# A change to a kernel

A Trainium2 kernel in Tile. Each change is traced through the code before it is run; then its result is given, and at the end why.

## The inputs

From the reference program:

~~~python
D_MODEL = 1024
BATCH = 1
SEQ = 512
DEPTH = 1
CHUNK = 64
HEAD_DIM = 64
N_HEADS_SB = 4
N_HEADS_CH = 8
CONV_CH = 256
CONV_WIDTH = 3
N_PREV_CHUNKS = 8
BAND = (N_PREV_CHUNKS + 1) * CHUNK
REL_CLIP = 128
Q_BLOCK = 128
D_SB = N_HEADS_SB * HEAD_DIM
D_CH = N_HEADS_CH * HEAD_DIM
D_MIX = D_SB + D_CH + CONV_CH
D_IN = 3 * D_SB + 3 * D_CH + 3 * CONV_CH
N_OUT_GROUPS = D_MIX // HEAD_DIM
D_FF = ((8 * D_MODEL // 3 + 255) // 256) * 256
EPS = 1e-6
CONV_CH_2 = D_MODEL
CONV_WIDTH_2 = 31
N_Q_HEADS = 16
N_KV_HEADS = 2
GROUP = N_Q_HEADS // N_KV_HEADS
ATTN_W = N_Q_HEADS * HEAD_DIM
KV_W = N_KV_HEADS * HEAD_DIM
WINDOW = 128
BLOCK = 128
ROPE_THETA = 10000.0
PEER_HEADS = 8
N_KEYS = 128
N_EXPERTS = N_KEYS * N_KEYS
PEER_DKEY = 256
PEER_DHALF = PEER_DKEY // 2
PEER_TOPK = 16
PEER_CHUNK = 128
IN_COLS = 2 * CONV_CH_2 + ATTN_W + 2 * KV_W + 2 * D_MODEL
NEG = -1e30
_drawn_inputs = setup_inputs
def setup_inputs(seed=0):
    out = dict(first_inputs(seed))
    for name, value in second_inputs(seed + 1).items():
        if name != "x":
            out[name + "_2"] = value
    return out
def setup_inputs(seed=0):
    import zlib
    import numpy as np
    out = dict(_drawn_inputs(seed))
    spreads = {}
    factors = {'q_norm_w': 4.404,
     'k_norm_w': 5.506,
     'out_norm_w': 3.567,
     'ffn_norm_w': 4.873,
     'norm1_g_2': 8.0,
     'b_in_2': 8.0,
     'conv_b_2': 64.0,
     'conv_ln_g_2': 64.0,
     'conv_ln_b_2': 64.0,
     'attn_sinks_2': 200.0,
     'norm2_g_2': 64.0,
     'final_g_2': 23.037}
    for name, (base, spread) in spreads.items():
        noise = np.random.default_rng([zlib.crc32(name.encode()), seed]).standard_normal(out[name].shape)
        drawn = base * np.exp(spread * noise) if base else spread * noise
        out[name] = __import__('jax').numpy.asarray(drawn.astype(out[name].dtype))
    for name, factor in factors.items():
        out[name] = (out[name] * factor).astype(out[name].dtype)
    return out
~~~

## The kernel

This version passes the check below. Parts that the changes do not touch are left out, as marked.

~~~python
import math
from itertools import chain
from contextlib import ExitStack
import numpy as np
import concourse.bass as bass
import concourse.tile as tile
from concourse import mybir
F32 = mybir.dt.float32
F32R = mybir.dt.float32r
BF16 = mybir.dt.bfloat16
I32 = mybir.dt.int32
U32 = mybir.dt.uint32
AF = mybir.ActivationFunctionType
ALU = mybir.AluOpType
AX = mybir.AxisListType
PSUM = bass.MemoryType.PSUM
DRAM = bass.MemoryType.DRAM
P = 128
T = 512
D = 1024
KT = 8
NB = 4
EPS = 1e-6
NEG = -1e30
NFF = 22
NOCT = 16
TBB = 5
TUNE = dict(l1=5, sb=2, l2=5, z1=3.5, zk=0.0, w1=3.0, s1=6.0, sk=0.003, p1=3.0, stag=1.0, s2=4.0, p2=2.8, r1=2.5, r2=5.0,
            o2=3.0, cv=1.0, cg=1.7, g=3.0, gy=6.0)
SEQ1 = "v012a3gggggg"
GSP = (2, 4, 6, 8)
CVG = (1, 3, 5)
PRE1 = ((0, 3, 4, 1, 2), (6, 5), (7,))
TC = 16
NTC = T // TC
NRES = 2
VORD = list(range(NOCT - 1, NOCT - 1 - NRES, -1)) + list(range(NOCT - NRES))
PAR = {}
_n = 0
for _name, _w in (("attn_norm", 8), ("out_norm", 8), ("ffn_norm", 8), ("qn", 1), ("kn", 1), ("cw1", 6),
                  ("norm1", 8), ("b_in", 42), ("cw2", 248), ("cb2", 8), ("ln_g", 8), ("ln_b", 8),
                  ("norm2", 8), ("final", 8), ("inv", 1), ("sinks", 16), ("bv", 128), ("rbc", 8)):
    PAR[_name] = (_n, _w)
    _n += _w
NPAR = _n
U_GLU = 24 + 8 + 66
NU_BASE = U_GLU + 42 + 24 + 16
class Merge:
    def __init__(self, **width):
        self.t = 0.0
        self.width = width
        self.active = []
        self.queue = {k: [] for k in width}
    def spawn(self, lane, gen):
        self.queue[lane].append(gen)
        self.fill(lane)
    def fill(self, lane):
        while self.queue[lane] and sum(e[2] == lane for e in self.active) < self.width[lane]:
            self.active.append([self.t, self.queue[lane].pop(0), lane])
    def side(self, lanes=None):
        s = min((e for e in self.active if lanes is None or e[2] in lanes), key=lambda e: e[0])
        self.t = max(self.t, s[0])
        try:
            cost, gap = next(s[1])
        except StopIteration:
            self.active.remove(s)
            self.fill(s[2])
            return
        self.t += cost
        s[0] = self.t + gap
    def drain(self, lanes):
        while any(e[2] in lanes for e in self.active):
            self.side()
    def run(self, gen):
        out = []
        def top():
            out.append((yield from gen))
        for cost in top():
            if isinstance(cost, tuple):
                self.drain(cost)
                continue
            if callable(cost):
                while not cost():
                    self.side()
                continue
            self.t += cost
            while self.active and min(e[0] for e in self.active) <= self.t:
                self.side()
        return out[0]
def body(tc, a, upto=None, auto=False):
    nc = tc.nc
    V, S, G, PE = nc.vector, nc.scalar, nc.gpsimd, nc.tensor
    with ExitStack() as ctx:
        if not auto:
            ctx.enter_context(tc.manual_schedule())
        def mkpool(stack, name, **k):
            return stack.enter_context(tc.tile_pool(name=name, bufs=1, **k))
        cst = mkpool(ctx, "cst")
        wp = mkpool(ctx, "wp")
        hx = mkpool(ctx, "hx")
        ap = mkpool(ctx, "ap")
        def slot(name, dt=F32):
            return ap.tile([P, KT, T], dt, tag="slot", name=name, bufs=2)
        dr = mkpool(ctx, "dr", space=DRAM)
        preload = lambda i: nc.scalar.preload_act_table_set(i)
        xT = cst.tile([P, KT, T], F32, name="xT")
        x_in = a["x_t"].rearrange("p (k t) -> p k t", k=KT)
        par = cst.tile([P, NPAR], F32, name="par")
        nc.scalar.dma_start(par, a["par"])
        nc.sync.dma_start(xT[:, 0:2], x_in[:, 0:2])
        def pc(name, i=0, n=1):
            c = PAR[name][0] + i
            return par[:, c:c + n]
        ones = cst.tile([P, P], F32, name="ones")
        V.memset(ones, 1.0)
        nones = cst.tile([P, P], F32, name="nones")
        V.memset(nones, -1.0)
        half = cst.tile([P, 64], F32, name="half")
        V.memset(half, -0.5)
        ident = cst.tile([P, P], F32, name="ident")
        G.affine_select(ident, ones, pattern=[[1, P]], base=0, channel_multiplier=-1,
                        compare_op=ALU.is_equal, fill=0.0)
        ntri = cst.tile([P, P], F32, name="ntri")
        G.affine_select(ntri, nones, pattern=[[-1, P]], base=0, channel_multiplier=1,
                        compare_op=ALU.is_ge, fill=0.0)
        AHEAD = 2
        NU = NU_BASE + 256
# ... lines 128 to 130 left out
        def src(i):
            if i < NU_BASE:
                return a["w"], i // 2
            i -= NU_BASE
            return (a["u"], i // 2) if i < 128 else (a["v"], (i - 128) // 2)
        def feed(upto_unit):
            upto_unit = min(upto_unit, NU)
            while st["split"] < upto_unit:
                i = st["split"]
                while st["dma"] < min(i + 3, NU):
                    j = st["dma"]
                    t, n = src(j)
                    raws[j // 2] = wp.tile([P, 2, D], F32, tag="raw", name=f"raw{j}", bufs=2)
                    pr_ = t[n].rearrange("p (u c) -> p u c", u=2)
                    if j == 0:
                        for e in range(2):
                            nc.sync.dma_start(raws[0][:, e], pr_[:, e])
                            nc.sync.dma_start(xT[:, 2 + 3 * e:5 + 3 * e], x_in[:, 2 + 3 * e:5 + 3 * e])
                    else:
                        nc.sync.dma_start(raws[j // 2], pr_)
                    st["dma"] += 2
                r = raws[i // 2][:, i % 2, :]
                hi = wp.tile([P, D], F32R, tag="whi", name=f"w{i}h", bufs=3)
                lo = wp.tile([P, D], F32R, tag="wlo", name=f"w{i}l", bufs=3)
# ... lines 155 to 158 left out
        def unit(ahead=AHEAD):
            i = st["use"]
            feed(i + 1 + ahead)
            st["use"] += 1
            return parts.pop(i)
        prod_n = [0]
        cur = [None]
        def prod():
            if prod_n[0] % 8 == 0:
                cur[0] = unit()
            c = (prod_n[0] % 8) * P
            prod_n[0] += 1
            return cur[0][0][:, c:c + P], cur[0][1][:, c:c + P]
        def mm3(out, lh, ll, rh, rl, first, last):
            PE.matmul(out, lh, rl, start=first, stop=False)
            PE.matmul(out, ll, rh, start=False, stop=False)
            PE.matmul(out, lh, rh, start=False, stop=last)
        pps = ExitStack()
        ctx.enter_context(pps)
        psm = mkpool(pps, "psm", space=PSUM)
        ph = ExitStack()
        ctx.enter_context(ph)
        wk = mkpool(ph, "wk")
        NT2 = 48
        def t2(name, dt=F32):
            return wk.tile([P, T], dt, tag="t2", name=name, bufs=NT2)
        def pmm(name):
            return psm.tile([P, T], F32, tag="ps", name=name, bufs=8)
        psd = pmm
        def linear(hs, name):
            o = pmm(name)
            n = len(hs)
            for k in range(n):
                lh, ll = prod()
                mm3(o, lh, ll, hs[k][0], hs[k][1], k == 0, k == n - 1)
                yield 0.65
            return o
        def split(src, name, scale=None, lo_eng=V):
            h, l = t2(name + "h", F32R), t2(name + "l", F32R)
            if scale is None:
                S.activation(h, src, AF.Copy)
                lo_eng.tensor_tensor(l, src, h.bitcast(F32), ALU.subtract)
            else:
                S.activation(h, src, AF.Copy, scale=scale)
                lo_eng.scalar_tensor_tensor(l, src, scale, h.bitcast(F32), ALU.mult, ALU.subtract)
            return h, l
        def sumsq(acc, xk, k, name, E=V):
            if k == 0:
                acc = hx.tile([P, T], F32, tag="acc", name=name + "acc")
                S.activation(acc, xk, AF.Square)
            else:
                sq = t2(f"{name}sq{k}")
                S.activation(sq, xk, AF.Square)
                E.tensor_tensor(acc, acc, sq, ALU.add)
            return acc
        def rms_steps(acc, name, out, gap=0.0):
            yield 0, gap
            s_ = psd(name + "st")
            for b in range(NB):
                PE.matmul(s_[:, b:b + 1], acc[:, b * P:(b + 1) * P], ones[:, 0:1], start=True, stop=True)
            v = hx.tile([P, 2, NB], F32, tag="r4", name=name + "v", bufs=2)
            V.tensor_scalar(v[:, 0], s_[:, :NB], 1.0 / D, EPS, ALU.mult, ALU.add)
            G.tensor_tensor(v[:, 1], v[:, 0], half[:, :NB], ALU.pow)
            yield 0.3, 1.6
            rb = psd(name + "rb")
            for b in range(NB):
                PE.transpose(rb[:, b * P:(b + 1) * P], v[:, 1, b:b + 1].to_broadcast([P, P]), ident)
            r = hx.tile([P, T], F32, tag="rt", name=name + "r", bufs=1)
            S.activation(r, rb, AF.Copy)
            out[:] = [v[:, 1], r]
            yield 0.9, 0.6
        def norm_in(k, wname, nxt):
            if k == 0:
                cur_n[:] = [slot(wname + "h", F32R), slot(wname + "l", F32R)]
            h, l = cur_n[0][:, k], cur_n[1][:, k]
            S.activation(h, xT[:, k, :], AF.Copy, scale=pc(wname, k))
            V.scalar_tensor_tensor(l, xT[:, k, :], pc(wname, k), h.bitcast(F32), ALU.mult, ALU.subtract)
            nxt.append((h, l))
        cur_n = []
        preload("natural_log_exp_and_others")
        tn = TUNE
        mg = Merge(at=tn["l1"], sb=tn["sb"], ln=1, cv=1, cg=1, ls=1, oh=1)
        run = mg.run
        y_tok = [t2(f"y{k}").rearrange("p (b d) -> p b d", b=NB) for k in range(KT)]
        ys = [None] * KT
        def group_norm(g):
            yg = y_tok[g // 2][:, :, (g % 2) * 64:(g % 2) * 64 + 64]
            sq = wk.tile([P, NB, 64], F32, tag="gsq", name=f"gsq{g}", bufs=1)
            S.activation(sq, yg, AF.Square)
            s_ = wk.tile([P, 3, NB], F32, tag="gst", name=f"gst{g}", bufs=4)
            V.tensor_reduce(s_[:, 0], sq, axis=AX.X, op=ALU.add)
            V.tensor_scalar(s_[:, 1], s_[:, 0], 1.0 / 64, EPS, ALU.mult, ALU.add)
            G.tensor_tensor(s_[:, 2], s_[:, 1], half[:, :NB], ALU.pow)
            V.tensor_tensor(yg, yg, s_[:, 2][:, :, None].to_broadcast([P, NB, 64]), ALU.mult)
        def y_transpose(k):
            pt = psd(f"yT{k}")
            for b in range(NB):
                PE.transpose(pt[:, b * P:(b + 1) * P], y_tok[k][:, b, :], ident)
            ys[k] = split(pt, f"ys{k}", scale=pc("out_norm", k))
        Q = {}
        def sb_head(h):
            q, k = Q[f"qa{h // 2}"], Q[f"ka{h // 2}"]
            rows = slice((h % 2) * 64, (h % 2) * 64 + 64)
            wts = {}
            carry = None
            for kb in (3, 2, 1, 0):
                c0 = kb * P
                n = T - c0
                z = psd(f"z{h}{kb}")
                zz = z[:, c0:]
                PE.matmul(zz, k[rows, c0:c0 + P], q[rows, c0:], start=True, stop=True)
                ab = t2(f"ab{h}{kb}")
                S.activation(ab[:, c0:], zz, AF.Abs)
                S.activation(ab[:, c0:], ab[:, c0:], AF.Exp, scale=-1.0)
                S.activation(ab[:, c0:], ab[:, c0:], AF.Ln, bias=1.0)
                sp = t2(f"sp{h}{kb}")
                V.scalar_tensor_tensor(sp[:, c0:], zz, 0.0, ab[:, c0:], ALU.max, ALU.add)
                G.affine_select(sp[:, c0:c0 + P], sp[:, c0:c0 + P], pattern=[[1, P]], base=0,
                                channel_multiplier=-1, compare_op=ALU.is_gt, fill=0.0)
                yield n * 0.00167, tn["z1"] + n * tn["zk"]
                PE.matmul(zz, ntri, sp[:, c0:], start=False, stop=True, skip_group_check=True)
                if carry is not None:
                    PE.matmul(z[:, c0 + P:], nones, carry[:, c0 + P:], start=False, stop=True,
                              skip_group_check=True)
                w = t2(f"w{h}{kb}")
                S.activation(w[:, c0:], zz, AF.Exp)
# ... lines 285 to 287 left out
                if kb:
                    if carry is not None:
                        V.tensor_tensor(sp[:, c0 + P:], sp[:, c0 + P:], carry[:, c0 + P:], ALU.add)
                    carry = sp
                yield n * 0.003, tn["w1"]
            yield 0, 1.0
            o = psd(f"osb{h}")
# ... lines 295 to 306 left out
        def load_tb(h):
            if h < 8:
                tbs[h] = wk.tile([P, 256], F32, tag="tb", name=f"tb{h}", bufs=TBB)
                nc.sync.dma_start(tbs[h], a["tb"][h])
                G.memset(tbs[h][0:64, 192:256], NEG)
        def ch_head(h):
            q, k = qb_t[h // 2], kb_t[h // 2]
            rows = slice((h % 2) * 64, (h % 2) * 64 + 64)
            yield 0, tn["stag"] * (h % 2)
            tb = tbs.pop(h)
            sm = wk.tile([P, 2, NB], F32, tag="sm", name=f"sm{h}", bufs=5)
            for qb in range(NB):
# ... lines 319 to 328 left out
                m = wk.tile([P, 1], F32, tag="m", name=f"m{h}{qb}", bufs=8)
                V.tensor_reduce(m, s[:, :nk], axis=AX.X, op=ALU.max, negate=True)
                S.activation(s[:, :nk], s[:, :nk], AF.Exp, bias=m, accum_out=sm[:, 0, qb:qb + 1])
                yield nk * 0.00167, tn["s1"] + nk * tn["sk"]
                pt = psd(f"pt{h}{qb}")
                for kb in range(qb + 1):
                    PE.transpose(pt[:, kb * P:(kb + 1) * P], s[:, kb * P:(kb + 1) * P], ident)
                pT = t2(f"pT{h}{qb}")
                if qb % 2:
                    S.activation(pT[:, :nk], pt[:, :nk], AF.Copy)
                else:
                    V.tensor_copy(pT[:, :nk], pt[:, :nk])
                yield nk * 0.00167, tn["p1"]
                o = psd(f"och{h}{qb}")
                for kb in range(qb + 1):
# ... lines 344 to 351 left out
            if h % 2:
                yield 0, tn["gy"]
                y_transpose(2 + h // 2)
                yield 0.9, 0
        def conv_side(c, ac):
            yield 0, 6.0
            pt = psd(f"cvt{c}")
            for b in range(NB):
                PE.transpose(pt[:, b * P:(b + 1) * P], ac[:, b * P:(b + 1) * P], ident)
            V.tensor_copy(y_tok[6 + c], pt.rearrange("p (b d) -> p b d", b=NB))
            group_norm(12 + 2 * c)
            group_norm(13 + 2 * c)
            yield 0.9, tn["gy"]
            y_transpose(6 + c)
            yield 0.9, 0
# ... lines 367 to 371 left out
        rr = []
        mg.spawn("ln", rms_steps(acc, "n1", rr, 4.0))
        va = [t2(f"va{i}").rearrange("p (b c) -> p b c", b=2) for i in range(2)]
        qb_t, kb_t, vb = [], [], []
        qkr = wk.tile([P, 2, 8, NB], F32, name="qkr")
        qkw = cst.tile([P, 1], F32, name="qkw")
        V.tensor_tensor(qkw, pc("qn"), pc("kn"), ALU.mult)
        bsel = wk.tile([P, 2], F32, name="bsel")
# ... lines 380 to 395 left out
        def qk_stat(s, i, sq):
# ... lines 397 to 400 left out
            tmp = wk.tile([P, NB, 2], F32, tag="qkv", name=f"qkv{s}{i}", bufs=2)
# ... lines 402 to 416 left out
        def qk_pair(i, sqs):
            yield from qk_stat(0, i, sqs[0])
            yield from qk_stat(1, i, sqs[1])
            for h in (2 * i, 2 * i + 1):
                mg.spawn("at", ch_head(h))
        def block1():
# ... lines 423 to 425 left out
            for x in SEQ1:
                if x == "a":
                    for i, n in enumerate(("qa0", "qa1", "ka0", "ka1")):
                        o = yield from linear(hs, n)
                        if first:
                            yield ("ln",)
                            first = False
                        Q[n] = t2(n)
                        V.scalar_tensor_tensor(Q[n], o, 0.125 if i < 2 else 1.0, rr[1], ALU.mult, ALU.mult)
                    for b, o in enumerate((yield from v_proj(256, "va", hs))):
                        S.activation(va[b // 2][:, b % 2, :], o[:, :256], AF.Copy, scale=rr[0][:, b:b + 1])
                    for h in range(4):
                        mg.spawn("sb", sb_head(h))
                elif x == "v":
                    for b, o in enumerate((yield from v_proj(512, "vb", hs))):
                        if first:
                            yield ("ln",)
                            first = False
                        t = t2(f"vb{b}")
                        S.activation(t, o, AF.Copy, scale=rr[0][:, b:b + 1])
                        vb.append(t)
                elif x in "0123":
# ... lines 448 to 452 left out
                    for s in range(2):
                        o = yield from linear(hs, f"qkb{s}{i}")
                        if first:
                            yield ("ln",)
                            first = False
                        t = t2(f"qk{s}{i}")
# ... lines 459 to 464 left out
                        sqs.append(sq)
                    mg.spawn("ln", qk_pair(i, sqs))
                else:
                    i = len(gs)
                    o = yield from linear(hs, f"g{i}")
# ... lines 470 to 484 left out
                    V.tensor_tensor(ac, ac, gs[c], ALU.mult)
                    mg.spawn("cv", conv_side(c, ac))
            gs.clear()
            npre = 3
            us = [unit(0) for _ in range(npre)]
            pre = [pmm(f"wo{m}") for m in range(npre)]
            for ks in PRE1:
                for k in ks:
                    if ks is PRE1[-1]:
                        yield ("at", "sb", "ln", "cv")
                    yield lambda k=k: ys[k] is not None
                for m in range(npre):
                    for k in ks:
                        c = slice(k * P, (k + 1) * P)
                        mm3(pre[m], us[m][0][:, c], us[m][1][:, c], ys[k][0], ys[k][1], k == PRE1[0][0], k == PRE1[-1][-1])
                        yield 0.65
            us = hs = None
            feed(st["use"] + 2)
            acc = yield from residual(ys, "wo", "ffn_norm", fs, pre)
            ys[:] = [None] * KT
            return acc
        def residual(hs, name, wname, nxt, pre=()):
            acc = None
            for m in range(KT):
                o = pre[m] if m < len(pre) else (yield from linear(hs, f"{name}{m}"))
                V.tensor_tensor(xT[:, m, :], xT[:, m, :], o, ALU.add)
                norm_in(m, wname, nxt)
                acc = sumsq(acc, xT[:, m, :], m, name)
            return acc
        def dump(ts):
            for k in range(KT):
                nc.sync.dma_start(a["dbg"].rearrange("p (k t) -> p k t", k=KT)[:, k], ts[k])
        fs = []
        acc = run(block1())
        if upto == "x1":
            return dump([xT[:, k] for k in range(KT)])
        mg.spawn("ln", rms_steps(acc, "n2", rr, 2.0))
        hid, ns = [], []
        def ffn():
            for i in range(NFF):
                og = yield from linear(fs, f"gate{i}")
                if i == 0:
                    yield ("ln",)
                ou = yield from linear(fs, f"up{i}")
                g_, u_ = t2(f"sg{i}"), t2(f"su{i}")
# ... lines 530 to 533 left out
                hid.append(split(g_, f"hid{i}", lo_eng=G))
            fs.clear()
            return (yield from residual(hid, "down", "norm1", ns))
        cos_t = wk.tile([P, T], F32, name="cos_t")
        sin_t = wk.tile([P, T], F32, name="sin_t")
        hpi = wk.tile([P, 1], F32, name="hpi")
        V.memset(hpi, math.pi / 2)
        def rope_tables():
            pi_ = wk.tile([P, T], I32, tag="t2", name="posi", bufs=NT2)
# ... lines 543 to 548 left out
            c1 = 6.28125
            c2 = float(np.float32(np.floor((2 * math.pi - c1) * 2.0 ** 21) / 2.0 ** 21))
            c3 = float(np.float32(2 * math.pi - c1 - c2))
            for c in (c1, c2, c3):
                V.scalar_tensor_tensor(ang, kf, -c, ang, ALU.mult, ALU.add)
# ... lines 554 to 557 left out
            yield 0, 0
        preload("silu_and_others")
        mg.spawn("at", rope_tables())
        acc = run(ffn())
        hid.clear()
        if upto == "x2":
            return dump([xT[:, k] for k in range(KT)])
        perm = wk.tile([P, P], F32, name="perm")
        V.memset(perm, 0.0)
        for g in range(2):
            c = 64 * g
            V.tensor_scalar(perm[:, c:c + 32], ident[:, c + 32:c + 64], -1.0, None, ALU.mult)
            V.tensor_copy(perm[:, c + 32:c + 64], ident[:, c:c + 32])
        identb = wk.tile([P, P], BF16, name="identb")
        V.tensor_copy(identb, ident)
        band = wk.tile([P, 2, 4 * P], BF16, name="band")
        zb = wk.tile([P, P], BF16, name="zb")
        V.memset(zb, 0.0)
        for c in range(8):
            blk = band[:, c // 4, (c % 4) * P:(c % 4 + 1) * P]
            if c == 0:
                V.memset(blk, NEG)
            elif c % 2 == 0:
                G.affine_select(blk, zb, pattern=[[1, P]], base=0, channel_multiplier=-1,
                                compare_op=ALU.is_gt, fill=NEG)
            else:
                G.affine_select(blk, zb, pattern=[[-1, P]], base=0, channel_multiplier=1,
                                compare_op=ALU.is_ge, fill=NEG)
        nsk = wk.tile([P, 16], F32, name="nsk")
        V.tensor_scalar(nsk, pc("sinks", 0, 16), -1.0, None, ALU.mult)
        onesd = wk.tile([P, P], F32, name="onesd")
        V.memset(onesd, 1.0 / D)
        mg.spawn("ln", rms_steps(acc, "n3", rr, 2.0))
        cys, s1 = [None] * KT, {}
        def conv31(i, u):
            E, e = (G, "g") if i in CVG else (V, "v")
            acc = t2(f"cy{i}")
            w = lambda j: pc("cw2", i * 31 + j)
            E.tensor_scalar(acc, u, w(30), pc("cb2", i), ALU.mult, ALU.add)
            for s in range(1, 31):
                if E is V:
                    V.scalar_tensor_tensor(acc[:, s:], u[:, :T - s], w(30 - s), acc[:, s:], ALU.mult, ALU.add)
                    yield 0, tn["cv"]
                else:
                    t = t2(f"cvt{i}{s}")
                    S.activation(t[:, s:], u[:, :T - s], AF.Copy, scale=w(30 - s))
                    G.tensor_tensor(acc[:, s:], acc[:, s:], t[:, s:], ALU.add)
                    yield 0, tn["cg"]
            cys[i] = acc
            if e in s1:
                E.tensor_tensor(s1[e], s1[e], acc, ALU.add)
            else:
                s1[e] = t2("s1" + e)
                E.tensor_copy(s1[e], acc)
            yield 0, 0.6
        cs = []
        def layer_norm():
            V.tensor_tensor(s1["v"], s1["v"], s1["g"], ALU.add)
            yield 0, 8.0
            mup = psd("mu")
            PE.matmul(mup, onesd, s1["v"], start=True, stop=True)
            mu = s1["g"]
            S.activation(mu, mup, AF.Copy)
            yield 0.9, 0.5
            acc = None
            for i in range(KT):
                (V, G)[i % 2].tensor_tensor(cys[i], cys[i], mu, ALU.subtract)
                acc = sumsq(acc, cys[i], i, "ln")
                yield 0, 0.8
            lr = []
            yield from rms_steps(acc, "ln", lr, 6.0)
            for i in range(KT):
                V.scalar_tensor_tensor(cys[i], cys[i], pc("ln_g", i), lr[1], ALU.mult, ALU.mult)
                S.activation(cys[i], cys[i], AF.Silu, bias=pc("ln_b", i))
                cs.append(split(cys[i], f"cs{i}", lo_eng=(V, G)[i % 2]))
                yield 0, 1.2
            s1.clear()
            cys.clear()
        kt2, v2, q2 = [], [], [None] * KT
        def rope(t, name, put):
            yield 0, tn["r1"]
            rot = psd(name + "rot")
            PE.matmul(rot, perm, t, start=True, stop=True)
            t_ = t2(name + "r")
            G.tensor_tensor(t_, t, cos_t, ALU.mult)
            V.tensor_tensor(t, rot, sin_t, ALU.mult)
            G.tensor_tensor(t_, t_, t, ALU.add)
            put(t_)
            yield 0.9, tn["r2"]
        os_ = [None] * KT
        def swa(i):
            q, k = q2[i], kt2[0]
            oq = t2(f"oq{i}")
            for n, (pr, e) in enumerate(((0, 0), (0, 1), (1, 0), (1, 1))):
                rows = slice(e * 64, e * 64 + 64)
                head = 2 * i + e
                sc = psd(f"w{i}{n}")
                sv = sc.rearrange("p (b k) -> p b k", b=2)
                PE.matmul(sc, identb, band[:, pr], start=True, stop=False, skip_group_check=True)
                for b in range(2):
                    qb = 2 * pr + b
                    k0 = max(qb - 1, 0) * P
                    PE.matmul(sv[:, b, (P if qb == 0 else 0):], q[rows, qb * P:(qb + 1) * P],
                              k[rows, k0:(qb + 1) * P], start=False, stop=True, skip_group_check=True)
                m = wk.tile([P, 6, 2], F32, tag="m2", name=f"m2{i}{n}", bufs=8)
                sink = nsk[:, head:head + 1].to_broadcast([P, 2])
                V.tensor_reduce(m[:, 0], sv, axis=AX.X, op=ALU.max, negate=True)
                V.scalar_tensor_tensor(m[:, 1], m[:, 0], 0.125, sink, ALU.mult, ALU.min)
                V.tensor_tensor(m[:, 2], m[:, 1], sink, ALU.subtract)
                S.activation(m[:, 3], m[:, 2], AF.Exp)
                s = t2(f"p{i}{n}")
                for b in range(2):
                    S.activation(s[:, b * 256:b * 256 + 256], sv[:, b], AF.Exp, scale=0.125, bias=m[:, 1, b:b + 1],
                                 accum_out=m[:, 4, b:b + 1])
                V.tensor_tensor(m[:, 5], m[:, 3], m[:, 4], ALU.add)
                V.reciprocal(m[:, 5], m[:, 5])
                yield 1.1, tn["s2"]
                pt = psd(f"pt2{i}{n}")
                c0 = P if pr == 0 else 0
                for c in range(c0 // P, 4):
                    PE.transpose(pt[:, c * P:(c + 1) * P], s[:, c * P:(c + 1) * P], ident)
                pT = t2(f"pT2{i}{n}")
                if e:
                    S.activation(pT[:, c0:], pt[:, c0:], AF.Copy)
                else:
                    V.tensor_copy(pT[:, c0:], pt[:, c0:])
                yield 0.86, tn["p2"]
                o = psd(f"o2{i}{n}")
                for b in range(2):
                    qb = 2 * pr + b
# ... lines 688 to 690 left out
                                  v2[qb - 1 + c][:, e * 64:(e + 1) * 64], start=c == cs_[0], stop=c == 1)
                V.tensor_tensor(oq.rearrange("p (b e d) -> p b e d", b=NB, e=2)[:, 2 * pr:2 * pr + 2, e],
                                o[:, :P].rearrange("p (b d) -> p b d", b=2),
                                m[:, 5][:, :, None].to_broadcast([P, 2, 64]), ALU.mult)
                yield 0.86, 0.3
            yield 0, tn["o2"]
            pt = psd(f"oT{i}")
            for b in range(NB):
                PE.transpose(pt[:, b * P:(b + 1) * P], oq[:, b * P:(b + 1) * P], ident)
            os_[i] = split(pt, f"os{i}")
            q2[i] = None
            yield 0.9, 0
        def block2():
            mg.width["at"] = tn["l2"]
            o = yield from linear(ns, "k2")
            yield ("ln",)
            kr = t2("kr")
            V.tensor_tensor(kr, o, rr[1], ALU.mult)
            S.activation(kr, kr, AF.Identity, bias=pc("b_in", 24))
            mg.spawn("at", rope(kr, "k2", kt2.append))
            vt = t2("v2")
            for b, o in enumerate((yield from v_proj(128, "v2", ns))):
                V.scalar_tensor_tensor(vt[:, b * P:(b + 1) * P], o[:, :P], rr[0][:, b:b + 1], pc("bv", 0, P),
                                       ALU.mult, ALU.add)
                v2.append(vt[:, b * P:(b + 1) * P])
            gates_ = []
            def some(upto_):
                while len(gates_) < upto_:
                    i = len(gates_)
                    n, base = (("ga", 34), ("gc", 26))[i // 8]
                    o = yield from linear(ns, f"{n}{i % 8}")
                    t = t2(f"{n}{i % 8}")
                    V.tensor_tensor(t, o, rr[1], ALU.mult)
                    gates_.append((t, base + i % 8))
            for i2 in range(0, KT, 2):
                for i in (i2, i2 + 1):
                    o = yield from linear(ns, f"q2{i}")
                    t = t2(f"qr{i}")
                    V.tensor_tensor(t, o, rr[1], ALU.mult)
                    S.activation(t, t, AF.Identity, bias=pc("b_in", 16 + i))
                    def put(r, i=i):
                        q2[i] = r
                    mg.spawn("at", chain(rope(t, f"q2{i}", put), swa(i)))
                us = []
                for i in (i2, i2 + 1):
                    ov = yield from linear(ns, f"val{i}")
                    u = t2(f"u{i}")
                    V.tensor_tensor(u, ov, rr[1], ALU.mult)
                    og = yield from linear(ns, f"gl{i}")
                    sg = t2(f"sgl{i}")
                    V.tensor_tensor(sg, og, rr[1], ALU.mult)
                    us.append((u, sg))
                for i in (i2, i2 + 1):
                    u, sg = us[i - i2]
                    S.activation(sg, sg, AF.Sigmoid, bias=pc("b_in", 8 + i))
                    V.scalar_tensor_tensor(u, u, pc("b_in", i), sg, ALU.add, ALU.mult)
                    mg.spawn("cg" if i in CVG else "cv", conv31(i, u))
                yield from some(GSP[i2 // 2])
            yield from some(16)
            ns.clear()
            yield ("cv", "cg", "at")
            for t, c in gates_[:KT]:
                S.activation(t, t, AF.Sigmoid, bias=pc("b_in", c))
            ga, gc = [g[0] for g in gates_[:KT]], [g[0] for g in gates_[KT:]]
            mg.spawn("ln", layer_norm())
            for i in range(KT):
                o = yield from linear(os_, f"ao{i}")
                V.tensor_tensor(ga[i], ga[i], o, ALU.mult)
            os_.clear()
            yield ("ln",)
            for t, c in gates_[KT:]:
                S.activation(t, t, AF.Sigmoid, bias=pc("b_in", c))
            gates_.clear()
            ms = []
            for i in range(KT):
                oc = yield from linear(cs, f"co{i}")
                t = gc[i]
                V.tensor_tensor(t, t, oc, ALU.mult)
                V.tensor_tensor(t, t, ga[i], ALU.add)
                ga[i] = gc[i] = None
                ms.append(split(t, f"ms{i}"))
            cs.clear()
            return (yield from residual(ms, "wo2", "norm2", hp))
        hp = []
        acc = run(block2())
        if upto == "x3":
            return dump([xT[:, k] for k in range(KT)])
        cos_t = sin_t = None
        ph.close()
        ph = ExitStack()
        h2p = ExitStack()
        h2pool = mkpool(h2p, "h2p", side="right")
        wk = mkpool(ph, "wk2")
        NT2 = 8
        h2 = []
        def norm2():
            h2h = h2pool.tile([P, KT, T], F32R, name="h2h")
            h2l = h2pool.tile([P, KT, T], F32R, name="h2l")
            for k in range(KT):
                t = t2(f"h2n{k}")
                S.activation(t, xT[:, k, :], AF.Copy, scale=pc("norm2", k))
                G.tensor_tensor(t, t, rr[1], ALU.mult)
                S.activation(h2h[:, k], t, AF.Copy)
                G.tensor_tensor(h2l[:, k], t, h2h[:, k].bitcast(F32), ALU.subtract)
                h2.append((h2h[:, k], h2l[:, k]))
                yield 0, 4.0
        iota = wk.tile([P, P], F32, name="iota")
        G.iota(iota, pattern=[[1, P]], base=0, channel_multiplier=0, allow_small_or_imprecise_dtypes=True)
        stop_ = [wk.tile([P, 2, NB, 16], F32, name=f"stop{h}") for h in range(8)]
        itop_ = [wk.tile([P, 2, NB, 16], F32, name=f"itop{h}") for h in range(8)]
        iu = wk.tile([P, NB, 16], U32, name="iu")
        IJG = wk.tile([P, NB, 3, P], F32, name="IJG")
        def top16(vals, idx, x, n):
            V.max(vals[:, 0:8], x)
            V.max_index(idx[:, 0:8], vals[:, 0:8], x)
            V.match_replace(x, vals[:, 0:8], x, -3.0e38)
            V.max(vals[:, 8:16], x)
            V.max_index(idx[:, 8:16], vals[:, 8:16], x)
        def head_lists(h, qs):
            so, io = stop_[h], itop_[h]
            sk = wk.tile([P, 2, P], F32, tag="sk", name=f"skeys{h}", bufs=2)
            nc.sync.dma_start(sk, a["sk"].rearrange("p (l n) -> p l n", l=16)[:, 2 * h:2 * h + 2])
            yield 0, 3.0
            for c in range(2):
                s_ = psd(f"sk{h}{c}")
                for b in range(NB):
                    PE.matmul(s_[:, b * P:(b + 1) * P], qs[c][:, b * P:(b + 1) * P], sk[:, c, :],
                              start=True, stop=True)
                sc = t2(f"skc{h}{c}")
# ... lines 820 to 825 left out
        def head_best(h):
            so, io = stop_[h], itop_[h]
            best = wk.tile([P, 3, NB, 16], F32, tag="best", name=f"best{h}", bufs=2)
            pos = wk.tile([P, 2, NB, 16], U32, tag="pos", name=f"pos{h}", bufs=2)
# ... lines 830 to 836 left out
            ab = wk.tile([P, 2, NB, 16], F32, tag="pab", name=f"pab{h}", bufs=2)
# ... lines 838 to 856 left out
        g_dr = dr.tile([NOCT, P, NTC, 8, TC], F32, name="g_dr")
        a_dr = [dr.tile([P, 8, T], F32, name=f"a_dr{o}") for o in range(NOCT - NRES)]
        def gates():
            for b in range(NB):
# ... lines 861 to 864 left out
                ij = wk.tile([P, 3, P], F32, tag="ij", name=f"ij{b}", bufs=2)
                S.activation(ij, pt[:, :3 * P].rearrange("p (c t) -> p c t", c=3), AF.Copy)
                yield 0.7, 1.0
                def hots(t0):
                    v4 = lambda o: o.rearrange("p (t n) -> p t n", t=4)
                    o0, o1 = t2(f"oi{b}{t0}", F32R), t2(f"oj{b}{t0}")
                    V.tensor_tensor(v4(o0), iota[:, None, :].to_broadcast([P, 4, P]),
                                    ij[:, 0, t0:t0 + 4][:, :, None].to_broadcast([P, 4, P]), ALU.is_equal)
                    for t in range(4):
                        V.tensor_scalar(o1[:, t * P:(t + 1) * P], iota, ij[:, 1, t0 + t:t0 + t + 1],
                                        ij[:, 2, t0 + t:t0 + t + 1], ALU.is_equal, ALU.mult)
                    hl = wk.tile([P, 4, 2, P], F32R, tag="hl", name=f"hl{b}{t0}", bufs=3)
                    S.activation(hl[:, :, 0], v4(o1), AF.Copy)
                    return o0, v4(o1), hl
                def lows(o0, o1, hl):
                    V.tensor_tensor(hl[:, :, 1], o1, hl[:, :, 0].bitcast(F32), ALU.subtract)
# ... lines 881 to 883 left out
                for t0 in range(0, P, 4):
# ... lines 885 to 895 left out
                    if t0 % TC == 0:
                        stage = wk.tile([P, P, TC], F32, tag="stage", name=f"stage{b}{t0}", bufs=2)
# ... lines 898 to 902 left out
                    if t0 % TC == TC - 4:
                        n = (b * P + t0) // TC
                        nc.gpsimd.dma_start(g_dr[:, :, n].rearrange("o i j t -> i o j t"),
                                            stage.rearrange("p (o j) t -> p o j t", o=NOCT))
                    yield 0.43, tn["g"]
            yield 0, 0
        aocts = {}
        def peer_u():
            mg.spawn("ln", rms_steps(acc, "n4", rr, 2.0))
            for h in range(8):
                qs = []
                for c in range(2):
                    o = yield from linear(hp, f"pq{h}{c}")
                    if h + c == 0:
                        yield ("ln",)
                        mg.spawn("ln", norm2())
                    t = t2(f"pqs{h}{c}")
                    V.tensor_tensor(t, o, rr[1], ALU.mult)
                    qs.append(t)
                mg.spawn("ls", head_lists(h, qs))
            yield ("ln",)
            hp.clear()
            cur_n.clear()
            for h in range(8):
                mg.spawn("ls", head_best(h))
            mg.spawn("ls", gates())
            for o in range(NOCT):
# ... lines 930 to 936 left out
                if o < NOCT - NRES:
                    nc.scalar.dma_start(a_dr[o], ao)
                else:
                    aocts[o] = ao
        octs = {}
        def last_phase():
            nonlocal wk, ph, NT2
            ph.close()
            ph = ExitStack()
            ctx.enter_context(ph)
            wk = mkpool(ph, "wk3")
            NT2 = 12
            fetch_g(0)
        def fetch_g(n):
            if n < NOCT:
                go = wk.tile([P, NTC, 8, TC], F32, tag="goct", name=f"goct{n}", bufs=2)
                nc.sync.dma_start(go, g_dr[VORD[n]])
                octs[n] = go
        def fetch_a(n):
            if n < NOCT and VORD[n] not in aocts:
                aocts[VORD[n]] = slot(f"aocv{n}")
                nc.sync.dma_start(aocts[VORD[n]], a_dr[VORD[n]])
        run(peer_u())
        h2.clear()
        h2p.close()
        pps.close()
        psm = mkpool(ctx, "psm3", space=PSUM)
        psd = pmm = lambda name: psm.tile([P, T], F32, tag="acc", name=name, bufs=8)
        acc8 = [psm.tile([P, T], F32, tag="acc", name=f"acc{m}", bufs=8) for m in range(KT)]
        def weighted(n, j):
            ao, go = aocts[VORD[n]], octs[n]
            w = t2(f"wv{n}{j}")
            V.tensor_tensor(w.rearrange("p (c t) -> p c t", c=NTC),
                            ao[:, j].rearrange("p (c t) -> p c t", c=NTC), go[:, :, j, :], ALU.mult)
            return split(w, f"wv{n}{j}") + unit()
        def mix(m, q, first, last):
            wh, wl, vh, vl = q
            c = slice(m * P, (m + 1) * P)
            mm3(acc8[m], vh[:, c], vl[:, c], wh, wl, first, last)
        NLAST = 3
        for n in range(NOCT):
            fetch_g(n + 1)
            fetch_a(n + 1)
            for j in range(8 if n < NOCT - 1 else 8 - NLAST):
                q = weighted(n, j)
                for m in range(KT):
# ... lines 983 to 985 left out
        qs = [weighted(NOCT - 1, j) for j in range(8 - NLAST, 8)]
        sq = None
        for m in range(KT):
            for i, q in enumerate(qs):
                mix(m, q, False, i == NLAST - 1)
            V.tensor_tensor(xT[:, m, :], xT[:, m, :], acc8[m], ALU.add)
            sq = sumsq(sq, xT[:, m, :], m, "fin")
            S.activation(xT[:, m, :], xT[:, m, :], AF.Copy, scale=pc("final", m))
        acc8 = None
        for _ in rms_steps(sq, "fin", rr):
            pass
        out = a["out"].rearrange("p (k t) -> p k t", k=KT)
        for m in range(KT):
            (G if m % 3 == 2 else V).tensor_tensor(xT[:, m, :], xT[:, m, :], rr[1], ALU.mult)
            (nc.sync, nc.scalar)[m % 2].dma_start(out[:, m], xT[:, m, :])
def units_of(w):
    K, M = w.shape
    return list(w.reshape(K // P, P, M // P, P).transpose(2, 0, 1, 3).reshape(-1, 8, P, P)
                .transpose(0, 2, 1, 3).reshape(-1, P, 1024))
def units_nat(w):
    K, M = w.shape
    per = 1024 // M
    return list(w.reshape(K // (P * per), per, P, M).transpose(0, 2, 1, 3).reshape(-1, P, 1024))
def pair(us):
    return np.stack(us).reshape(-1, 2, P, 1024).transpose(0, 2, 1, 3).reshape(-1, P, 2048)
def col(v):
    return np.asarray(v).reshape(-1, P).T
def layout(inp):
    f = {k: np.asarray(v) for k, v in inp.items()}
    w1 = f["w_in"][0]
    us = []
    qb, kb, gb = units_of(w1[:, 768:1280]), units_of(w1[:, 1280:1792]), units_of(w1[:, 2304:3072])
    for x in SEQ1:
        if x == "a":
            us += units_of(w1[:, 0:512]) + units_nat(w1[:, 512:768])
        elif x == "v":
            us += units_nat(w1[:, 1792:2304])
        elif x == "g":
            us.append(gb.pop(0))
        else:
            us += [qb[int(x)], kb[int(x)]]
    us += units_of(f["w_out"][0])
    ga, up = units_of(f["w_gate"][0]), units_of(f["w_up"][0])
    for g, u in zip(ga, up):
        us += [g, u]
    us += units_of(f["w_down"][0])
    hperm = np.stack([np.arange(8), 8 + np.arange(8)], 1).reshape(-1)
    fperm = (hperm[:, None] * 64 + np.arange(64)).reshape(-1)
    w2, b2 = f["w_in_2"][0], f["b_in_2"][0]
    val, gate = units_of(w2[:, :1024]), units_of(w2[:, 1024:2048])
    us += units_of(w2[:, 3072:3200])
    us += units_nat(w2[:, 3200:3328])
    uq = units_of(w2[:, 2048:3072][:, fperm])
    gg = units_of(w2[:, 4352:5376]) + units_of(w2[:, 3328:4352])
    done = 0
    for i in range(0, 8, 2):
        us += [uq[i], uq[i + 1], val[i], gate[i], val[i + 1], gate[i + 1]] + gg[done:GSP[i // 2]]
        done = GSP[i // 2]
    us += gg[done:]
    us += units_of(f["w_attn_o_2"][0][fperm])
    us += units_of(f["w_conv_out_2"][0])
    us += units_of(f["w_out_2"][0])
    us += units_of(f["w_peer_q_2"][0])
    assert len(us) == NU_BASE
    par = np.zeros((P, NPAR), np.float32)
    def put(name, v):
        c, n = PAR[name]
        assert v.shape == (P, n), (name, v.shape)
        par[:, c:c + n] = v
    put("attn_norm", col(f["attn_norm_w"][0]))
    put("out_norm", col(f["out_norm_w"][0]))
    put("ffn_norm", col(f["ffn_norm_w"][0]))
    put("qn", np.tile(f["q_norm_w"][0], 2)[:, None])
    put("kn", np.tile(f["k_norm_w"][0], 2)[:, None])
    put("cw1", f["conv_w"][0].reshape(3, 2, P).transpose(2, 0, 1).reshape(P, 6))
    rb = f["rel_bias"][0]
    put("rbc", np.broadcast_to(rb[:, 256], (P, 8)))
    idx = np.minimum(256 + np.arange(P)[:, None] - np.arange(256)[None, :], 256)
    put("norm1", col(f["norm1_g_2"][0]))
    bq = b2[2048:3072][fperm]
    put("b_in", col(np.concatenate([b2[:2048], bq, b2[3072:]])))
    put("cw2", f["conv_w_2"][0].reshape(31, 8, P).transpose(2, 1, 0).reshape(P, 248))
    put("cb2", col(f["conv_b_2"][0]))
    put("ln_g", col(f["conv_ln_g_2"][0]))
    put("ln_b", col(f["conv_ln_b_2"][0]))
    put("norm2", col(f["norm2_g_2"][0]))
    put("final", col(f["final_g_2"]))
    inv = (10000.0 ** (-(np.arange(32) / 32))).astype(np.float32)
    put("inv", np.tile(inv, 4)[:, None])
    put("sinks", np.broadcast_to(f["attn_sinks_2"][0][hperm], (P, 16)))
    put("bv", np.broadcast_to(b2[3200:3328], (P, 128)))
    u = f["peer_u_2"][0].reshape(P, P, KT, P).transpose(1, 3, 2, 0).reshape(64, 2, P, 1024)
    v = f["peer_v_2"][0].reshape(P, P, D).transpose(1, 0, 2).reshape(NOCT, 8, P, 1024)
    v = v[VORD].reshape(64, 2, P, 1024)
    return dict(
        x_t=f["x"][0].T.reshape(KT, P, T).transpose(1, 0, 2).reshape(P, KT * T),
        w=pair(us), par=par, tb=rb[:, idx],
        u=u.transpose(0, 2, 1, 3).reshape(64, P, 2048), v=v.transpose(0, 2, 1, 3).reshape(64, P, 2048),
        sk=f["peer_sub_keys_2"][0].reshape(16, P, P).transpose(2, 0, 1).reshape(P, 2048),
        pos=f["positions_2"].reshape(1, T),
    )
def kernel(**inputs):
    import concourse.bacc as bacc
    from concourse.bass_utils import run_bass_kernel_spmd
    nc = bacc.Bacc("TRN2", target_bir_lowering=False, num_devices=1)
    arrays, aps = {}, {}
    for name, v in layout(inputs).items():
        v = np.ascontiguousarray(v)
        arrays[f"in_{name}"] = v
        aps[name] = nc.dram_tensor(f"in_{name}", v.shape, mybir.dt.from_np(v.dtype), kind="ExternalInput").ap()
    aps["out"] = nc.dram_tensor("out_t", (P, KT * T), F32, kind="ExternalOutput").ap()
    with tile.TileContext(nc) as tc:
        body(tc, aps)
    r = run_bass_kernel_spmd(nc, [arrays], core_ids=[0])
    got = r.results[0]["out_t"]
    return got.reshape(P, KT, T).transpose(2, 1, 0).reshape(1, T, D)
~~~

## The check

Each version is built for the chip and then run in the instruction-level simulator with its race detector on. The run must end, and the outputs must be finite and agree with the reference within bounds. A version can fail by a data race, a semaphore race, a deadlock, NaN or inf, wrong values, a read of memory that it has not written, or a refusal by the build. The simulator fills memory that was never written with NaN and refuses most reads of bytes that still belong to an earlier tile. Tile gives a tile its slot at its first write; tiles of one tag take their slots in the order in which the code first writes them, while other ready work may be reordered; a deadlock over slots is found when the kernel is built.

## Change 1, to the kernel above

~~~diff
--- before.py
+++ after.py
@@ -26,7 +26,7 @@
 NOCT = 16
 TBB = 5
 TUNE = dict(l1=5, sb=2, l2=5, z1=3.5, zk=0.0, w1=3.0, s1=6.0, sk=0.003, p1=3.0, stag=1.0, s2=4.0, p2=2.8, r1=2.5, r2=5.0,
-            o2=3.0, cv=1.0, cg=1.7, g=3.0, gy=6.0)
+            o2=3.0, np=4, ln=8.0, cv=1.0, cg=1.7, g=3.0, gy=6.0)
 SEQ1 = "v012a3gggggg"
 GSP = (2, 4, 6, 8)
 CVG = (1, 3, 5)
@@ -223,7 +223,7 @@
             rb = psd(name + "rb")
             for b in range(NB):
                 PE.transpose(rb[:, b * P:(b + 1) * P], v[:, 1, b:b + 1].to_broadcast([P, P]), ident)
-            r = hx.tile([P, T], F32, tag="rt", name=name + "r", bufs=1)
+            r = hx.tile([P, T], F32, tag="rt", name=name + "r", bufs=2)
             S.activation(r, rb, AF.Copy)
             out[:] = [v[:, 1], r]
             yield 0.9, 0.6
@@ -613,7 +613,7 @@
         cs = []
         def layer_norm():
             V.tensor_tensor(s1["v"], s1["v"], s1["g"], ALU.add)
-            yield 0, 8.0
+            yield 0, tn["ln"]
             mup = psd("mu")
             PE.matmul(mup, onesd, s1["v"], start=True, stop=True)
             mu = s1["g"]
@@ -746,18 +746,20 @@
                     V.scalar_tensor_tensor(u, u, pc("b_in", i), sg, ALU.add, ALU.mult)
                     mg.spawn("cg" if i in CVG else "cv", conv31(i, u))
                 yield from some(GSP[i2 // 2])
-            yield from some(16)
-            ns.clear()
+            yield from some(16 - tn["np"])
             yield ("cv", "cg", "at")
             for t, c in gates_[:KT]:
                 S.activation(t, t, AF.Sigmoid, bias=pc("b_in", c))
-            ga, gc = [g[0] for g in gates_[:KT]], [g[0] for g in gates_[KT:]]
+            ga = [g[0] for g in gates_[:KT]]
             mg.spawn("ln", layer_norm())
             for i in range(KT):
                 o = yield from linear(os_, f"ao{i}")
                 V.tensor_tensor(ga[i], ga[i], o, ALU.mult)
             os_.clear()
+            yield from some(16)
+            ns.clear()
             yield ("ln",)
+            gc = [g[0] for g in gates_[KT:]]
             for t, c in gates_[KT:]:
                 S.activation(t, t, AF.Sigmoid, bias=pc("b_in", c))
             gates_.clear()
@@ -1041,8 +1043,10 @@
     for i in range(0, 8, 2):
         us += [uq[i], uq[i + 1], val[i], gate[i], val[i + 1], gate[i + 1]] + gg[done:GSP[i // 2]]
         done = GSP[i // 2]
-    us += gg[done:]
+    npost = TUNE["np"]
+    us += gg[done:16 - npost]
     us += units_of(f["w_attn_o_2"][0][fperm])
+    us += gg[16 - npost:]
     us += units_of(f["w_conv_out_2"][0])
     us += units_of(f["w_out_2"][0])
     us += units_of(f["w_peer_q_2"][0])
~~~

### Trace

1. The hunks, in order.
 - `TUNE` gains `np=4` and `ln=8.0`, which are numbers only.
 - Tag `rt` in pool `hx` goes from `bufs=1` to `bufs=2`, [P, T] F32 each.
 - The first gap in `layer_norm` becomes `tn["ln"]`.
 - `block2` makes 12 gates before the drain. The last four come after the `ao` products, `ns.clear()` moves behind them, and `gc` is built after `yield ("ln",)`.
 - `layout` puts `gg[12:16]` behind the attention output units.

2. Is the weight stream still in the consumer's order? `GSP` is (2, 4, 6, 8), so the loop leaves `gates_` at 8 entries.
 - `some(12)` consumes gg[8:12], then `ao0..ao7` consume 8 units, `some(16)` consumes gg[12:16], and `co0` follows.
 - `layout` emits gg[8:12], the attention output, gg[12:16], then `w_conv_out_2`.
 - The count is unchanged: 4 + 8 + 4 against the earlier 8 + 8. `assert len(us) == NU_BASE` holds, and every `prod()` finds its own matrix.

3. Are the gate lists complete when read? `ga` reads `gates_[:KT]` with 12 entries present, giving 8. `gc` reads `gates_[KT:]` after `some(16)`, giving 16 - 8 = 8 tiles, written by `V.tensor_tensor(t, o, rr[1], ALU.mult)`. Their bases are 26 + 0..7. Sigmoid runs after that on the same tiles. No name is read before it is assigned.

4. Do the late gates multiply by the right `rr[1]`? `layer_norm` runs `rms_steps(acc, "ln", lr, 6.0)`, which assigns `lr[:]` and leaves `rr` alone, so `rr[1]` is still `n3r`. With one `rt` buffer, `lnr` would need the slot of `n3r` while gates 12..15 still have to read it. With two, the sequence n1r, n2r, n3r, lnr, n4r, finr can alternate 0, 1, 0, 1, 0, 1. `lnr` takes the slot of `n2r`, whose readers ended in `ffn`. `n4r` comes after the readers of `n3r`. The second slot is what lets `lnr` be written while `n3r` is still to be read.

5. Does `ns` survive? It holds slices of the two `slot` tiles `norm1h` and `norm1l`. The next writer of that tag is `norm_in` with `norm2` inside `residual(ms, ...)`, after `co7`. Gates 12..15 read `ns` before that and `ns.clear()` follows them, so these bytes are intact.

6. Can `t2` run out and close a cycle? During `ao` the visible live tiles are 12 gates, 8 `cys`, 2 `s1` and 16 in `os_`, 38 plus squares. The old order held 16 gates there. After `os_.clear()` four gates arrive. At the end of `layer_norm`, `cs` holds 16 beside 16 gates, which is 32. That is under 48, so the pressure falls. The late `linear` uses `ps` like any other product, with `o` read by VectorE. All new operands are the already legal PSUM-by-SBUF product.

7. Is there space for the second `rt`? It costs 2048 bytes per partition while `wk` with `NT2 = 48` is open. The fixed tiles already come near the limit, so a byte sum is due, with small tiles padded to 32 bytes.
 - `cst`: xT 16384; par has 523 columns, 2092 bytes, padded 2112; ones, nones, ident, ntri 4 × 512 = 2048; half 256; qkw 32. Sum 20832.
 - `wp`: raw 2 × 8192, whi 3 × 4096, wlo 3 × 4096. Sum 40960.
 - `ap`: 2 × 16384 = 32768.
 - `hx`: acc 2048, r4 2 × 32 = 64, rt now 2 × 2048 = 4096. Sum 6208, earlier 4160.

8. Pool `wk`, printed tiles only.
 - t2 48 × 2048 = 98304; gsq 1024; gst 4 × 64 = 256; tb 5 × 1024 = 5120.
 - sm 5 × 32 = 160; m 8 × 32 = 256; qkr 256; bsel 32; qkv 2 × 32 = 64.
 - cos_t and sin_t 4096; hpi 32; perm 512; identb 256; band 2 × 512 × 2 = 2048; zb 256.
 - nsk 64; onesd 512; m2 8 × 64 = 512.
 - Sum: 98304 + 1024 + 256 + 5120 + 160 + 256 + 256 + 32 + 64 = 105472, then + 4096 + 32 + 512 + 256 + 2048 + 256 + 64 + 512 + 512 = 113760.

9. The total is 20832 + 40960 + 32768 + 6208 + 113760 = 214528 bytes. The Trainium skill, on its SBUF page, gives 224 KiB active per partition less 16 KiB of DMA-descriptor scratch, about 208 KiB usable, or 212992 bytes. The new total is 1536 over. The old one was 212480, which fits with 512 to spare, consistent with a passing version.

10. Could something give the 2048 bytes back? All five pools are open together: `wk` is entered on `ph`, closed only by `ph.close()` after `run(block2())`, and the other four live in `ctx`. Each tag keeps its own `bufs` slots, so `tb` and `gsq` are not lent to `band` or `onesd`. No hunk shrinks a tag: `NT2` stays 48 and `TBB` stays 5. Left-out lines can only add to this sum.

11. Do the later phases matter? With `wk` closed, `wk2` holds about 68 KiB in its printed tiles and `h2p` 32 KiB on top of 100768 bytes. The sum is near 198 KiB, so that phase fits as printed. Only the phase with 48 `t2` slots overflows.

12. Weighing. The data flow closes everywhere: stream order, `gc`, `ns`, and `n3r` beside `lnr` in two `rt` slots. The space total does not close: 214528 against 212992. An overflow is met while the kernel is built, ahead of any run. What remains uncertain is the exact usable figure, which the skill gives as approximate. The forecast is a refusal by the build for lack of SBUF.

Verdict before the run: the build refuses it (chance of passing: 12 in 100).

### Result

The version was refused by the build.

~~~text
ValueError: Not enough space for pool "wk" with 111.09375 kb per partition, max_allocated=0 in MemoryType.SB. There was 109.4375 kb per partition left
  Pool allocated at kernel.py:97
  line 1102, in kernel: body(tc, aps)
  line 93, in body: with ExitStack() as ctx:
~~~

## Trying a fix

Steps 7 to 9 found it: the message's 111.09375 kb is their 113760 bytes for `wk`, and its 109.4375 kb is what remains, 1696 short. The second `rt` slot set it off. Only `lnr` must avoid the live `n3r`, so a `t2` slot can hold it.

~~~diff
--- before.py
+++ after.py
@@ -224,5 +224,8 @@
             for b in range(NB):
                 PE.transpose(rb[:, b * P:(b + 1) * P], v[:, 1, b:b + 1].to_broadcast([P, P]), ident)
-            r = hx.tile([P, T], F32, tag="rt", name=name + "r", bufs=2)
+            if name == "ln":
+                r = t2(name + "r")
+            else:
+                r = hx.tile([P, T], F32, tag="rt", name=name + "r", bufs=1)
             S.activation(r, rb, AF.Copy)
             out[:] = [v[:, 1], r]
~~~

`hx` gives back 2048 bytes, so 111.4375 kb are left for the 111.09375 kb of `wk`. `n3r` keeps the single `rt` slot until `n4r`, after gates 12 to 15. The risk is one more live `t2` tile: near the end of `ao` about 12 gates, 16 in `os_`, 12 to 14 in `cs`, a few `cys` and `lnr` make some 45 of 48. The four gates moved behind the `ao` products more than pay for it. Chance of passing: 87 in 100.

The patched version passed the check.

The run confirms that the patched version fits and that 48 `t2` slots suffice with `lnr` among them; the live count of some 45 was not measured, and it was not run on a chip. The patch cures the fault and keeps every gate moved by the change. It gives up one free `t2` slot while `lnr` lives. Lowering `NT2` to 47 would also free 2048 bytes, untried, but would take the slot away for as long as `wk` is open.

## Why change 1 failed

A pool must fit in the bytes per partition that are left when its space is assigned; the rule comes from the message. The passing kernel was protected by its single `rt` slot: with it, 114112 bytes were left and `wk` fitted with 352 to spare. That slot was enough there because every gate had read `rr[1]` before `layer_norm` was spawned.

On a chip. The build refuses this version, so no program exists and nothing reaches a chip.

The trace in hindsight. Steps 7 to 9 decided it, and their cause is right. The 113760 bytes of step 8 are exactly what the message asks, so the left-out lines add nothing to `wk`.

Step 9 is false twice. "The new total is 1536 over": the message gives 113760 − 112064 = 1696. "212480, which fits with 512 to spare": 352. The trace's other pools sum to 100768 and its limit leaves 112224, 160 more than the message; the message does not show whether the limit or the pools differ.

Step 10 asks only for bytes given back by another tag. It does not ask whether `lnr` could use one of the `t2` slots, which step 6 had found under less pressure.

Step 6 misplaces the later count. By the yields, `layer_norm` needs about 35 units and the `ao` products at least 41.6, so `cs` fills while `os_` is still held. At its end there are 12 gates, 16 tiles in `cs` and 16 in `os_`, which is 44 and not 32. The pressure still falls, because the old order held four more gates there.

The refused version never ran, so steps 2 to 6 were not tested in it. The patched version keeps the reordered gates and `layout` and passes, which bears out steps 2, 3 and 5. For step 4 it shows that `n3r` survives with one `rt` slot once `lnr` lies elsewhere.

To carry over. When a change adds a buffer to a pool that stays open beside a nearly full one, add up all open pools in bytes at that phase, and ask whether the new tile could use a slot the full pool already holds.
